# A change to a kernel

A Trainium2 kernel in Tile for eight cores. Each change is traced through the code before it is run; then its result is given, and at the end why.

## The inputs

From the reference program:

~~~python
D_MODEL = 1024
BATCH = 1
SEQ = 128
DEPTH = 2
DEC_BATCH = 1
DEC_SEQ = 256
PAST_LEN = 128
GRID_W = 64
HEAD_DIM = 64
WIDTH_A = D_MODEL // 2
N_HEADS_A = WIDTH_A // HEAD_DIM
WIDTH_B = D_MODEL // 4
N_GROUPS_B = 4
GROUP_B = WIDTH_B // N_GROUPS_B
WIDTH_C = D_MODEL // 4
N_GROUPS_C = 4
GROUP_C = WIDTH_C // N_GROUPS_C
CHUNK = 128
MIX_WIDTH = WIDTH_A + WIDTH_B + WIDTH_C
PROJ_WIDTH = 3 * WIDTH_A + WIDTH_B + 2 * WIDTH_C
WIN_ROWS_MAX = 8
WIN_COLS = 16
D_FF = ((8 * D_MODEL // 3 + 127) // 128) * 128
N_SUB = 3
EPS = 1e-6
NEG = -1e30
kernel_name = 'hybrid_natten_fnet_gmlp_diffusion_step'
_first_inputs = setup_float32
_narrow_inputs = setup_float32
~~~

The reference program's inputs, by name, type and shape, before any split over the cores:

~~~text
x_prompt: bfloat16 [1, 128, 1024]
x_sample: bfloat16 [1, 256, 1024]
cache_k: bfloat16 [1, 2, 128, 8, 64]
cache_v: bfloat16 [1, 2, 128, 8, 64]
c: bfloat16 [1, 1024]
c_ctx: bfloat16 [1024]
ada_w: bfloat16 [2, 1024, 9216]
ada_b: bfloat16 [2, 9216]
norm_pre: bfloat16 [2, 3, 1024]
norm_post: bfloat16 [2, 3, 1024]
ffn_w_in: bfloat16 [2, 2, 1024, 5632]
ffn_w_out: bfloat16 [2, 2, 2816, 1024]
w_in: bfloat16 [2, 1024, 2304]
w_out: bfloat16 [2, 1024, 1024]
rpb: bfloat16 [2, 8, 15, 31]
gmlp_norm: bfloat16 [2, 4, 64]
gmlp_w: bfloat16 [2, 4, 128, 128]
gmlp_b: bfloat16 [2, 4, 128]
~~~

## The kernel

This version passes the check below.

~~~python
import numpy as np
import ml_dtypes
import concourse.bass as bass
import concourse.tile as tile
from concourse import mybir
BF = mybir.dt.bfloat16
F32 = mybir.dt.float32
F16 = mybir.dt.float16
I32 = mybir.dt.int32
ALU = mybir.AluOpType
ACT = mybir.ActivationFunctionType
AX = mybir.AxisListType
ALL8 = ("core_a", "core_b", "hbm")
G8 = [list(range(8))]
NEG = -1e30
EPS = 1e-6
def input_shard_spec():
    return {
        "ffn_w_out": (None, None, ALL8, None),
        "cache_k": (None, None, None, ALL8, None),
        "cache_v": (None, None, None, ALL8, None),
        "rpb": (None, ALL8, None, None),
    }
def _consts():
    cols = {}
    parts = []
    pos = 0
    def put(name, arr):
        nonlocal pos
        a = np.zeros((128, arr.shape[1]), np.float64)
        a[: arr.shape[0]] = arr
        cols[name] = (pos, arr.shape[1])
        parts.append(a)
        pos += arr.shape[1]
    put("ident", np.eye(128))
    put("ones", np.full((128, 128), 1.0 / 1024.0))
    hi = np.float64(ml_dtypes.bfloat16(EPS))
    put("epsl", np.ones((2, 128)))
    put("epsr", np.array([[hi] * 16, [EPS - hi] * 16]))
    n = np.arange(128)
    ang = 2 * np.pi * np.outer(n, n) / 128
    put("cp", np.cos(ang) / np.sqrt(128.0))
    put("sp", -np.sin(ang) / np.sqrt(128.0))
    n = np.arange(256)
    ang = 2 * np.pi * np.outer(n, n) / 256
    c, s = np.cos(ang) / 16.0, -np.sin(ang) / 16.0
    for a in range(2):
        for b in range(2):
            put(f"c{a}{b}", c[a * 128 : a * 128 + 128, b * 128 : b * 128 + 128])
            put(f"s{a}{b}", s[a * 128 : a * 128 + 128, b * 128 : b * 128 + 128])
    j = np.arange(64)
    cs = np.clip(j - 8, 0, 48)
    m = np.where((j[None, :] >= cs[:, None]) & (j[None, :] < cs[:, None] + 16), 0.0, NEG)
    put("mask", np.tile(m, (2, 4)))
    big = np.concatenate(parts, axis=1).astype(ml_dtypes.bfloat16)
    n = np.arange(64)
    ang = 2 * np.pi * np.outer(n, n) / 64
    c, s = np.cos(ang) / 8.0, np.sin(ang) / 8.0
    ch = np.stack([np.concatenate([c[:, h * 32 : h * 32 + 32], s[:, h * 32 : h * 32 + 32]], axis=1) for h in range(2)])
    return big, cols, ch.astype(ml_dtypes.bfloat16)
def kernel(tc, ins, outs):
    nc = tc.nc
    PE, V, S = nc.tensor, nc.vector, nc.scalar
    big, CC, ch = _consts()
    NBIG = big.shape[1]
    big_d = nc.inline_tensor(big, name="cbig")
    ch_d = nc.inline_tensor(ch, name="cchan")
    scr = [nc.dram_tensor(f"rpbscr{l}", [64, 7, 128], BF) for l in range(2)]
    pid = nc.sync.partition_id()
    pg = nc.sync.snap(pid // 2)
    ph = nc.sync.snap(pid % 2)
    pools = []
    def pool(name, bufs=1, **kw):
        p = tc.tile_pool(name=name, bufs=bufs, **kw)
        pools.append(p)
        return p.__enter__()
    cp = pool("const")
    wp = pool("weights")
    sb = pool("work", 2)
    ps = pool("psum", 2, space=bass.MemoryType.PSUM)
    loads = []
    depth = [4]
    def load(out, in_):
        ins_ = nc.sync.dma_start(out=out, in_=in_)
        if len(loads) >= depth[0]:
            tc.add_manual_dep(
                ins_.ins, loads[-depth[0]].ins.name,
                mybir.DependencyInfo(mybir.DependencyClass.Sync, mybir.DependencyReason.DATA), reason="throttle")
        loads.append(ins_)
        return ins_
    rows = cp.tile([128, 4, 128], BF, name="rows")
    nc.gpsimd.dma_start(out=rows[0:8, 0, :], in_=ins["c_ctx"].rearrange("(k f) -> k f", f=128))
    nc.gpsimd.dma_start(out=rows[8:16, 0, :], in_=ins["c"].rearrange("o (k f) -> (o k) f", f=128))
    xtok = cp.tile([48, 1024], BF, name="xtok")
    apid = S.partition_id()
    S.dma_start(out=xtok[0:16, :], in_=ins["x_prompt"][0, bass.ds(apid * 16, 16), :])
    S.dma_start(out=xtok[16:32, :], in_=ins["x_sample"][0, bass.ds(apid * 16, 16), :])
    S.dma_start(out=xtok[32:48, :], in_=ins["x_sample"][0, bass.ds(apid * 16 + 128, 16), :])
    tiny = cp.tile([128, 1], F32, name="tiny")
    V.memset(tiny[:], 0.0)
    S.activation(tiny[:], tiny[:], ACT.Tanh)
    cst = cp.tile([128, NBIG], BF, name="cst")
    NB0 = CC["epsr"][0] + CC["epsr"][1]
    nc.sync.dma_start(out=cst[:, 0:NB0], in_=big_d[:, 0:NB0])
    def C(name, p=128):
        o, n = CC[name]
        return cst[0:p, o : o + n]
    ident = C("ident")
    ada = {}
    def load_ada(l, s):
        t = wp.tile([128, 8, 384], BF, name=f"ada{l}{s}", tag=f"ada{s}")
        src = ins["ada_w"][l].rearrange("(k p) n -> p k n", p=128)
        for hh in range(4):
            load(t[:, hh * 2 : hh * 2 + 2, :], src[:, hh * 2 : hh * 2 + 2, bass.ds(pid * 384 + s * 3072, 384)])
        ada[l, s] = t
    load_ada(0, 0)
    nc.gpsimd.dma_start(out=rows[0:48, 3, :], in_=ins["norm_pre"].rearrange("l s (k f) -> (l s k) f", f=128))
    nc.gpsimd.dma_start(out=rows[48:96, 3, :], in_=ins["norm_post"].rearrange("l s (k f) -> (l s k) f", f=128))
    for l in range(2):
        nc.gpsimd.dma_start(out=rows[0:72, 1 + l, :], in_=ins["ada_b"][l].rearrange("(t f) -> t f", f=128))
    w1, w2 = {}, {}
    def load_ffn(l, i):
        t = wp.tile([128, 2, 8, 352], BF, name=f"w1_{l}{i}")
        src = ins["ffn_w_in"][l, i].rearrange("(k p) n -> p k n", p=128)
        for gu in range(2):
            for hh in range(4):
                load(t[:, gu, hh * 2 : hh * 2 + 2, :], src[:, hh * 2 : hh * 2 + 2, bass.ds(pid * 352 + gu * 2816, 352)])
        w1[l, i] = t
        t = wp.tile([128, 3, 1024], BF, name=f"w2_{l}{i}")
        for kk in range(3):
            n = 128 if kk < 2 else 96
            load(t[0:n, kk, :], ins["ffn_w_out"][l, i, kk * 128 : kk * 128 + n, :])
        w2[l, i] = t
    wi, wo = {}, {}
    def load_mix(l):
        t = wp.tile([128, 8, 352], BF, name=f"wi{l}")
        src = ins["w_in"][l].rearrange("(k p) n -> p k n", p=128)
        for dst, n, off in (
            (64, 64, pid * 64), (128, 64, pid * 64 + 512), (0, 64, pg * 64 + 1536), (192, 64, pid * 64 + 1024),
            (256, 32, pid * 32 + 2048), (288, 32, pg * 64 + (1 - ph) * 32 + 2048), (320, 32, pid * 32 + 1792),
        ):
            load(t[:, :, dst : dst + n], src[:, :, bass.ds(off, n)])
        wi[l] = t
        t = wp.tile([128, 1024], BF, name=f"wo{l}")
        load(t[0:64, :], ins["w_out"][l, bass.ds(pid * 64, 64), :])
        load(t[64:96, :], ins["w_out"][l, bass.ds(pid * 32 + 512, 32), :])
        load(t[96:128, :], ins["w_out"][l, bass.ds(pid * 32 + 768, 32), :])
        wo[l] = t
    rp = cp.tile([64, 2, 7, 128], BF, name="rp")
    nc.gpsimd.memset(rp[:], 0.0)
    load_ffn(0, 0)
    load_ada(0, 1)
    for l in range(2):
        load(rp[:, l, :, 48:79], ins["rpb"][l, :, 4:11, :].to_broadcast([64, 7, 31]))
    load_mix(0)
    load(cst[:, NB0:NBIG], big_d[:, NB0:NBIG])
    chan = cp.tile([64, 64], BF, name="chan")
    load(chan[:], ch_d[bass.ds(ph, 1), :, :].rearrange("o p f -> (o p) f"))
    for l in range(2):
        load(scr[l][:, :, :], rp[:, l])
    gw = cp.tile([128, 2, 128], BF, name="gw")
    load(gw[:], ins["gmlp_w"][:, bass.ds(pg, 1), :, :].rearrange("l o p q -> p (l o) q"))
    gbr = cp.tile([2, 128], BF, name="gbr")
    load(gbr[:], ins["gmlp_b"][:, bass.ds(pg, 1), :].rearrange("l o p -> (l o) p"))
    gnb = cp.tile([128, 2, 32], BF, name="gnb")
    for l in range(2):
        load(gnb[:, l, :], ins["gmlp_norm"][l, bass.ds(pg, 1), bass.ds(ph * 32, 32)].to_broadcast([128, 32]))
    ck = cp.tile([128, 2, 64], BF, name="ck")
    load(ck[:], ins["cache_k"][0, :, :, 0, :].rearrange("l t d -> t l d"))
    cv = cp.tile([128, 2, 64], BF, name="cv")
    load(cv[:], ins["cache_v"][0, :, :, 0, :].rearrange("l t d -> t l d"))
    bias = cp.tile([128, 2, 2, 256], BF, name="bias")
    for l in range(2):
        for r in range(4):
            src = bass.AP(scr[l], (3 - r) * 128 + 63, [[895, 64], [128, 4], [1, 64]])
            load(bias[(r % 2) * 64 : (r % 2) * 64 + 64, l, r // 2, :].rearrange("p (a k) -> p a k", a=4), src)
    load_ada(0, 2)
    depth[0] = 3
    load_ffn(0, 1)
    for s in range(3):
        load_ada(1, s)
    depth[0] = 2
    load_ffn(1, 0)
    load_mix(1)
    load_ffn(1, 1)
    def pst(tag, shape, dtype=F32, bufs=None):
        return ps.tile(shape, dtype, name=tag, tag=tag, bufs=bufs)
    def coll(stream, dst, src, pattern, how):
        with tc.collective(replica_groups=G8, shared_outs=[dst], sems=1, stream=stream) as cc:
            inc = cc.remote_dma_broadcast_einops(dst, src, remote_sem=cc.sems[0], **{how: pattern})
            cc.wait_inc(cc.sems[0], inc, acquire=[dst])
    def allgather(stream, dst, src):
        coll(stream, dst, src, "R p f -> S p R f", "repeat")
    def a2a(stream, dst, src):
        coll(stream, dst, src, "R p S f -> S p R f", "rearrange")
    def transpose_to(src, n_in, n_out, tag="tp"):
        p = pst("sm", [128, 128], BF, 3)
        PE.transpose(p[0:n_out, 0:n_in], src, ident[0:n_in, 0:n_in])
        return p[0:n_out, 0:n_in]
    STR = ["P", "S1", "S2"]
    TYPE = {"P": 0, "S1": 1, "S2": 1}
    manual = tc.manual_schedule(engines={mybir.EngineType.PE, mybir.EngineType.DVE, mybir.EngineType.Activation})
    manual.__enter__()
    cT = cp.tile([128, 112], F32, name="cT")
    V.tensor_copy(cT[:, 0:16], transpose_to(rows[0:16, 0, :], 16, 128))
    th = cp.tile([128, 16], F32, name="cth")
    S.activation(th[:], cT[:, 0:16], ACT.Tanh, scale=0.5)
    cb0 = cp.tile([128, 16], F32, name="cb0")
    V.scalar_tensor_tensor(cb0[:], th[:], 1.0, cT[:, 0:16], ALU.add, ALU.mult)
    cb = cp.tile([128, 2, 8], F16, name="cb")
    V.tensor_scalar(cb[:].rearrange("p a k -> p (a k)"), cb0[:], 0.5, None, ALU.mult)
    coef = {}
    modown = cp.tile([128, 6, 6], F32, name="modown")
    modall0 = cp.tile([128, 8, 6], F32, name="modall0")
    modall1 = cp.tile([128, 8, 6], F32, name="modall1")
    modall2 = cp.tile([128, 8, 6], F32, name="modall2")
    modall = cp.tile([128, 8, 18], F32, name="modall")
    def ada_mm(l, s):
        p = pst("sm", [128, 3, 2], F32, 3)
        for k in range(8):
            for i in range(3):
                PE.matmul(
                    p[:, i, :], ada[l, s][:, k, i * 128 : i * 128 + 128], cb[:, :, k],
                    start=k == 0 and i == 0, stop=k == 7 and i == 2)
        V.tensor_copy(modown[:, l * 3 + s, :], p[:].rearrange("p i t -> p (i t)"))
    def make_coef(l, s):
        g = l * 3 + s
        m = cp.tile([128, 24, 2], F32, name=f"mod{l}{s}")
        src = (modall0, modall1, modall2)[g][:] if g < 3 else modall[:, :, (g - 3) * 6 : (g - 2) * 6]
        V.tensor_tensor(
            m[:].rearrange("p (r i) t -> p r i t", r=8), src.rearrange("p r (i t) -> p r i t", t=2),
            adab[:, l, s * 24 : s * 24 + 24].rearrange("p (r i) -> p r i", r=8).unsqueeze(3).to_broadcast([128, 8, 3, 2]), ALU.add)
        gm = cp.tile([128, 8, 2], F32, name=f"G{l}{s}")
        V.scalar_tensor_tensor(gm[:], m[:, 8:16, :], 1.0, npre[:, g, :].unsqueeze(2).to_broadcast([128, 8, 2]), ALU.add, ALU.mult)
        am = cp.tile([128, 8, 2], F32, name=f"A{l}{s}")
        V.scalar_tensor_tensor(
            am[:], m[:, 16:24, :], 1.0 if s == 1 else 0.5, npost[:, g, :].unsqueeze(2).to_broadcast([128, 8, 2]), ALU.mult, ALU.mult)
        coef[l, s] = (m, gm, am)
    def bc(ap, ty):
        return ap[:, :, ty : ty + 1].to_broadcast([128, 8, 16])
    def stats(sq):
        st = pst("sm", [128, 16], F32, 3)
        PE.matmul(st[:], C("epsl", 2), C("epsr", 2), start=True, stop=False)
        for k in range(8):
            PE.matmul(st[:], C("ones"), sq[:, k, :], start=False, stop=k == 7)
        return st
    def rsqrt_steps(out, v, tag):
        shp = list(v.shape)
        y = sb.tile(shp, F32, name="rs_y", tag="rs_y" + tag)
        a = sb.tile(shp, F32, name="rs_a", tag="rs_a" + tag)
        V.tensor_scalar(y[:].bitcast(I32), v.bitcast(I32), -0.5, float(0x5F1FFFF9), ALU.mult, ALU.add)
        yield
        for it, (c1, c2) in enumerate(((-0.703952253, 1.6819139), (-0.5, 1.5))):
            V.tensor_tensor(a[:], y[:], y[:], ALU.mult)
            yield
            V.scalar_tensor_tensor(a[:], a[:], c1, v, ALU.mult, ALU.mult)
            yield
            V.scalar_tensor_tensor(out if it else y[:], a[:], c2, y[:], ALU.add, ALU.mult)
            yield
    hall = {}
    parts = {}
    def rbc(r):
        return r[:].unsqueeze(1).to_broadcast([128, 8, 16])
    def wide(s, tag, dt=F32, bufs=1):
        return sb.tile([128, 8, 16], dt, name=tag, tag=tag + "_" + s, bufs=bufs)
    def PRE(s, l, j, lead=None):
        m, gm, am = coef[l, j]
        sq, xg = lead
        st = stats(sq)
        yield
        r = sb.tile([128, 16], F32, name="r", tag="r2" + s)
        yield from rsqrt_steps(r[:], st[:], s)
        t = wide(s, "hx")
        V.tensor_tensor(t[:], xg[:], rbc(r), ALU.mult)
        h = wide(s, "h", F16, 2)
        V.tensor_tensor(h[:], t[:], bc(m[:, 0:8, :], TYPE[s]), ALU.add)
        ha = sb.tile([128, 8, 8, 16], F16, name="ha", tag="ha_" + s)
        allgather(s, ha[:].rearrange("p r k t -> p r (k t)"), h[:].rearrange("p k t -> p (k t)"))
        hall[s] = ha
        yield
    def lead_of(s, l, j):
        sq = wide(s, "sq2", BF)
        S.activation(sq[:], x[s][:], ACT.Square)
        xg = wide(s, "xg")
        V.tensor_tensor(xg[:], x[s][:], bc(coef[l, j][1], TYPE[s]), ALU.mult)
        return sq, xg
    def NORM(s, l, j):
        ty = TYPE[s]
        rv = rvs[s]
        y = pst("sm", [128, 8, 16], F32, 3)
        for r in range(8):
            PE.matmul(y[:].rearrange("p k t -> p (k t)"), ident, rv[:, r, :], start=r == 0, stop=r == 7)
        sq = wide(s, "sq1", BF)
        S.activation(sq[:], y[:], ACT.Square)
        yield
        am = coef[l, j][2]
        ay = wide(s, "ay")
        V.tensor_tensor(ay[:], y[:], bc(am, ty), ALU.mult)
        yield
        st = stats(sq)
        yield
        r = sb.tile([128, 16], F32, name="r", tag="r1" + s)
        yield from rsqrt_steps(r[:], st[:], s)
        V.tensor_tensor(ay[:], ay[:], rbc(r), ALU.mult)
        nl, nj = (l, j + 1) if j < 2 else (l + 1, 0)
        xb = wide(s, "sq2", BF) if nl == 2 else x[s]
        V.tensor_tensor(xb[:], x[s][:], ay[:], ALU.add)
        if nl == 2:
            finish(s, xb)
            yield
            return
        lead = lead_of(s, nl, nj)
        yield
        yield from PRE(s, nl, nj, lead)
    rvs, last = {}, {}
    def OUT(s, kparts):
        part = sb.tile([128, 8, 8, 16], BF, name="part", tag="part_" + s, bufs=1)
        for b in range(2):
            o = pst("out", [128, 4, 128], F32, 2)
            for n, (w, a) in enumerate(kparts):
                for mm in range(4):
                    m0 = (b * 4 + mm) * 128
                    PE.matmul(o[:, mm, :], w[:, m0 : m0 + 128], a, start=n == 0 and mm == 0, stop=n == len(kparts) - 1 and mm == 3)
            S.activation(part[:, :, b * 4 : b * 4 + 4, :].rearrange("p s m t -> p m s t"), o[:].rearrange("p m (s t) -> p m s t", t=16), ACT.Copy)
            if b:
                rv = sb.tile([128, 8, 128], BF, name="rv", tag="rv_" + s, bufs=1)
                a2a(s, rv[:], part[:].rearrange("p s m t -> p s (m t)"))
                rvs[s] = rv
            yield
    def FFN(s, l, i):
        ha = hall[s]
        a = sb.tile([128, 3, 128], BF, name="act", tag="act")
        for mt in range(3):
            n = 128 if mt < 2 else 96
            p = pst("in", [128, 2, 128], F32, 3)
            for gu in range(2):
                for k in range(8):
                    PE.matmul(
                        p[0:n, gu, :].rearrange("p (r t) -> p r t", t=16), w1[l, i][:, gu, k, mt * 128 : mt * 128 + n],
                        ha[:, :, k, :], start=k == 0, stop=k == 7)
            th = sb.tile([128, 128], F32, name="th", tag="th")
            S.activation(th[0:n], p[0:n, 0], ACT.Tanh, scale=0.5)
            yield
            g = sb.tile([128, 128], F32, name="g", tag="g")
            last["g"] = V.scalar_tensor_tensor(g[0:n], th[0:n], 1.0, p[0:n, 0], ALU.add, ALU.mult)
            yield
            V.scalar_tensor_tensor(a[0:n, mt, :], p[0:n, 1], 0.5, g[0:n], ALU.mult, ALU.mult)
            yield
        yield from OUT(s, [(w2[l, i][0 : (128 if kk < 2 else 96), kk, :], a[0 : (128 if kk < 2 else 96), kk, :]) for kk in range(3)])
    def finish(s, xb):
        n = STR.index(s)
        p = pst("sm", [16, 8, 128], BF, 3)
        for k in range(8):
            PE.transpose(p[:, k, :], xb[:, k, :], ident)
        xo = sb.tile([16, 1024], BF, name="xo", tag="xo")
        pf = p[:].rearrange("p k f -> p (k f)")
        S.activation(xo[:, 0:512], pf[:, 0:512], ACT.Copy)
        V.tensor_copy(xo[:, 512:1024], pf[:, 512:1024])
        xa = xall[n * 16 : n * 16 + 16]
        allgather(s, xa, xo[:])
        dst = outs[0][0] if s == "P" else outs[1][0, (n - 1) * 128 : n * 128]
        nc.sync.dma_start(out=dst.rearrange("(r t) d -> t r d", t=16), in_=xa)
    KT, gwT, gb, kvall = {}, {}, {}, {}
    def mix_consts(l):
        KT[l] = cp.tile([64, 384], F16, name=f"KT{l}")
        S.activation(KT[l][:, 256:384], transpose_to(ck[:, l, :], 128, 64), ACT.Copy)
        gwT[l] = cp.tile([128, 128], BF, name=f"gwT{l}")
        S.activation(gwT[l][:], transpose_to(gw[:, l, :], 128, 128), ACT.Copy)
    def mix_bias(l):
        for q in range(2):
            V.tensor_tensor(bias[:, l, q, :], bias[:, l, q, :], C("mask"), ALU.add)
    def gb_consts():
        t = cp.tile([128, 2], F32, name="gbT")
        V.tensor_copy(t[:], transpose_to(gbr[0:2, :], 2, 128))
        gb[0], gb[1] = t[:, 0:1], t[:, 1:2]
    R = {}
    def MT(s, l):
        ha = hall[s]
        r = R[s] = {}
        p = pst("in", [128, 128], F32, 3)
        for k in range(8):
            PE.matmul(p[:].rearrange("p (r t) -> p r t", t=16), wi[l][:, k, 64:192], ha[:, :, k, :], start=k == 0, stop=k == 7)
        q = sb.tile([64, 128], F16, name="qT", tag="qT_" + s)
        S.activation(q[:], p[0:64, :], ACT.Copy, scale=0.125)
        if s == "P":
            kt = sb.tile([64, 128], F16, name="kTP", tag="kTP")
            kd = kt[:]
        else:
            o = 0 if s == "S1" else 128
            kd = KT[l][:, o : o + 128]
        S.activation(kd, p[64:128, :], ACT.Copy)
        r["q"], r["k"] = q, kd
        yield
        hk = sb.tile([128, 8, 128], F16, name="hk", tag="hk")
        V.tensor_copy(hk[:].rearrange("p k (r t) -> p k r t", t=16), ha[:].rearrange("p r k t -> p k r t"))
        yield
        pf = pst("in", [128, 128], F32, 3)
        for k in range(8):
            PE.matmul(pf[0:64, :].rearrange("p (r t) -> p r t", t=16), wi[l][:, k, 0:64], ha[:, :, k, :], start=k == 0, stop=k == 7)
        f = sb.tile([64, 128], BF, name="fT", tag="fT_" + s)
        S.activation(f[:], pf[0:64, :], ACT.Copy)
        r["f"] = f
        yield
        c0 = 128 if s == "P" else 192
        n = 352 - c0
        p = pst("in", [128, n], F32, 3)
        for k in range(8):
            PE.matmul(p[:], hk[:, k, :], wi[l][:, k, c0:352], start=k == 0, stop=k == 7)
        vo = n - 160
        z = p[:, vo + 64 : vo + 160]
        x2 = sb.tile([128, 96], F32, name="x2", tag="x2")
        S.activation(x2[:], z, ACT.Square)
        kv = sb.tile([128, 128], BF, name="kv", tag="kv_" + s)
        S.activation(kv[:, 64 - vo : 128], p[:, 0 : vo + 64], ACT.Copy)
        r["v"] = kv[:, 64:128]
        if s == "P":
            kvall[l] = cp.tile([128, 8, 128], BF, name=f"kvall{l}")
            allgather("kv", kvall[l][:], kv[:])
        r["z"], r["x2"] = z, x2
        r["ot"] = sb.tile([128, 128], BF, name="ot", tag="ot_" + s)
        yield
    def MG(s, l):
        r = R[s]
        z, x2, ot = r["z"], r["x2"], r["ot"]
        zh = sb.tile([128, 96], F32, name="zh", tag="zh")
        S.activation(zh[:], z, ACT.Copy, scale=0.5)
        V.tensor_scalar(x2[:], x2[:], 0.044715, 1.0, ALU.mult, ALU.add)
        V.tensor_tensor(x2[:], x2[:], z, ALU.mult)
        S.activation(x2[:], x2[:], ACT.Tanh, scale=0.7978845608028654)
        yield
        ge = sb.tile([128, 96], F32, name="ge", tag="ge")
        V.scalar_tensor_tensor(ge[:], x2[:], 1.0, zh[:], ALU.add, ALU.mult)
        yield
        bs = sb.tile([128, 6], F32, name="bs", tag="bs")
        V.bn_stats(bs[:], ge[:, 0:64])
        yield
        mv = sb.tile([128, 2], F32, name="mv", tag="mv")
        V.bn_aggr(mv[:], bs[:])
        yield
        v = sb.tile([128, 1], F32, name="gv", tag="gv")
        V.tensor_scalar(v[:], mv[:, 1:2], EPS, None, ALU.add)
        yield
        rr = sb.tile([128, 1], F32, name="grr", tag="grr")
        yield from rsqrt_steps(rr[:], v[:], "g")
        vc = sb.tile([128, 32], F32, name="vc", tag="vc")
        V.scalar_tensor_tensor(vc[:], ge[:, 0:32], mv[:, 0:1], gnb[:, l, :], ALU.subtract, ALU.mult)
        yield
        vn = sb.tile([128, 32], BF, name="vn", tag="vn")
        V.tensor_scalar(vn[:], vc[:], rr[:], None, ALU.mult)
        yield
        sp = pst("sm", [128, 32], F32, 3)
        PE.matmul(sp[:], gwT[l][:], vn[:], start=True, stop=True)
        V.scalar_tensor_tensor(ot[:, 96:128], sp[:], gb[l], ge[:, 64:96], ALU.add, ALU.mult)
        yield
    def MF(s, l):
        xc = sb.tile([128, 64], BF, name="xc", tag="xc_" + s)
        fp = pst("sm", [128, 64], F32, 3)
        PE.matmul(fp[:], R[s]["f"][:], chan[:], start=True, stop=True)
        S.activation(xc[:], fp[:], ACT.Copy)
        R[s]["xc"] = xc
    def MA(s, l):
        me = R[s]
        ot = me["ot"]
        if s == "P":
            keys, vs, nk = me["k"], [me["v"]], 1
        else:
            keys, vs, nk = KT[l][:], [R["S1"]["v"], R["S2"]["v"], cv[:, l, :]], 3
        sc = pst("in", [128, nk * 128], F32, 3)
        PE.matmul(sc[:], me["q"][:], keys, start=True, stop=s == "P")
        if s != "P":
            PE.matmul(sc[:, 0:256], ident, bias[:, l, 0 if s == "S1" else 1, :], start=False, stop=True)
        yield
        mx = sb.tile([128, 1], F32, name="mx", tag="mx")
        V.tensor_reduce(mx[:], sc[:], AX.X, ALU.max, negate=True)
        pr = sb.tile([128, nk * 128], BF, name="pr", tag="pr")
        rs = sb.tile([128, 1], F32, name="rsum", tag="rsum")
        S.activation(pr[:], sc[:], ACT.Exp, bias=mx[:], accum_out=rs[:])
        yield
        pt = pst("sm", [128, nk, 128], BF, 3)
        for n in range(nk):
            PE.transpose(pt[:, n, :], pr[:, n * 128 : n * 128 + 128], ident)
        yield
        pT = sb.tile([128, nk, 128], BF, name="pT", tag="pT")
        V.tensor_copy(pT[:], pt[:])
        ri = sb.tile([128, 1], F32, name="ri", tag="ri")
        V.reciprocal(ri[:], rs[:])
        yield
        o = pst("sm", [128, 64], F32, 3)
        for n in range(nk):
            PE.matmul(o[:], pT[:, n, :], vs[n], start=n == 0, stop=n == nk - 1)
        S.activation(ot[:, 0:64], o[:], ACT.Copy, scale=ri[:])
        yield
        fo = pst("sm", [128, 32], F32, 3)
        if s == "P":
            lst = [(C("cp"), me["xc"][:, 0:32]), (C("sp"), me["xc"][:, 32:64])]
        else:
            b = 0 if s == "S1" else 1
            lst = []
            for a, o_ in enumerate(("S1", "S2")):
                lst += [(C(f"c{a}{b}"), R[o_]["xc"][:, 0:32]), (C(f"s{a}{b}"), R[o_]["xc"][:, 32:64])]
        for n, (a, b_) in enumerate(lst):
            PE.matmul(fo[:], a, b_, start=n == 0, stop=n == len(lst) - 1)
        S.activation(ot[:, 64:96], fo[:], ACT.Copy)
        yield
        p = transpose_to(ot[:], 128, 128)
        yield
        oT = sb.tile([128, 128], BF, name="oT", tag="oT")
        V.tensor_copy(oT[:], p)
        yield
        yield from OUT(s, [(wo[l][:], oT[:])])
    xall = cp.tile([48, 8, 1024], BF, name="xall")
    def go(g, n=1):
        for _ in range(n):
            if g is not None:
                next(g, None)
    def mix(*gs):
        for _ in range(7):
            for g in gs:
                go(g)
    def slot(X, A, B, hook=None):
        go(X)
        go(B)
        go(B); go(X); go(B); go(X)
        go(X)
        go(A)
        go(B, 3); go(X); go(B); go(X); go(B)
        go(B)
        go(X)
        go(A, 2)
        go(X); go(A); go(X)
        go(A, 6)
        go(X, 2)
        if hook:
            hook()
        go(A)
    x = {}
    xp_ = pst("sm", [128, 8, 48], BF, 3)
    for k in range(8):
        PE.transpose(xp_[:, k, :], xtok[:, k * 128 : k * 128 + 128], ident[0:48, 0:48])
    for n, s in enumerate(STR):
        x[s] = cp.tile([128, 8, 16], F32, name=f"x_{s}")
        V.tensor_copy(x[s][:], xp_[:, :, n * 16 : n * 16 + 16])
    sqs = {}
    for s in STR:
        sqs[s] = wide(s, "sq2", BF)
        S.activation(sqs[s][:], x[s][:], ACT.Square)
    r0 = {s: sb.tile([128, 16], F32, name="r", tag="r2" + s) for s in STR}
    mix(*[rsqrt_steps(r0[s][:], stats(sqs[s])[:], s) for s in STR])
    xr = {}
    for s in STR:
        xr[s] = wide(s, "xg")
        V.tensor_tensor(xr[s][:], x[s][:], rbc(r0[s]), ALU.mult)
    ada_mm(0, 0)
    allgather("mod", modall0[:], modown[:, 0, :])
    V.tensor_copy(cT[:, 16:112], transpose_to(rows[0:96, 3, :], 96, 128))
    npre = cT[:, 16:64].rearrange("p (g k) -> p g k", k=8)
    npost = cT[:, 64:112].rearrange("p (g k) -> p g k", k=8)
    adab = cp.tile([128, 2, 72], F32, name="adab")
    for l in range(2):
        V.tensor_copy(adab[:, l, :], transpose_to(rows[0:72, 1 + l, :], 72, 128))
    make_coef(0, 0)
    for s in STR:
        t = wide(s, "hx")
        V.tensor_tensor(t[:], xr[s][:], bc(coef[0, 0][1], TYPE[s]), ALU.mult)
        h = wide(s, "h", F16, 2)
        V.tensor_tensor(h[:], t[:], bc(coef[0, 0][0][:, 0:8, :], TYPE[s]), ALU.add)
        ha = sb.tile([128, 8, 8, 16], F16, name="ha", tag="ha_" + s)
        allgather(s, ha[:].rearrange("p r k t -> p r (k t)"), h[:].rearrange("p k t -> p (k t)"))
        hall[s] = ha
    warm = pst("in", [128, 128], F32, 3)
    for _ in range(36):
        PE.matmul(warm[:], ident, ident, start=True, stop=True)
    N = {"S1": None, "S2": None}
    for l in range(2):
        e = FFN("P", l, 0)
        if l:
            slot(e, N["S2"], N["S1"])
        else:
            slot(e, None, None)
            ada_mm(0, 1)
            allgather("mod", modall1[:], modown[:, 1, :])
        N["P"] = NORM("P", l, 0)
        slot(FFN("S1", l, 0), N["P"], N["S2"], (lambda: make_coef(0, 1)) if l == 0 else None)
        N["S1"] = NORM("S1", l, 0)
        if l == 0:
            gb_consts()
            mix_consts(0)
        slot(FFN("S2", l, 0), N["S1"], N["P"])
        N["S2"] = NORM("S2", l, 0)
        P, S1, S2 = N["P"], N["S1"], N["S2"]
        p, q, r = MT("P", l), MT("S1", l), MT("S2", l)
        pg, qg, rg = MG("P", l), MG("S1", l), MG("S2", l)
        pa, qa, ra = MA("P", l), MA("S1", l), MA("S2", l)
        go(p, 2)
        go(S1)
        go(p)
        go(S1, 7)
        go(p)
        go(S2)
        go(S1)
        go(pa)
        go(S2)
        go(S2)
        go(pg)
        go(S2)
        go(pa)
        MF("P", l)
        for _ in range(4):
            go(S2); go(pg)
        go(pa)
        if l == 0:
            ada_mm(0, 2)
            allgather("mod", modall2[:], modown[:, 2, :])
        go(pa)
        go(S2, 2)
        go(S2)
        go(q, 3)
        go(S2)
        go(pa)
        go(q)
        for _ in range(7):
            go(S2); go(pg)
        go(S2)
        go(pg, 3)
        go(pa, 5)
        MF("S1", l)
        go(qg, 5)
        if l == 0:
            mix_bias(0)
            make_coef(0, 2)
        go(r, 3)
        go(qg, 3)
        P = N["P"] = NORM("P", l, 1)
        go(r)
        go(qg, 4)
        go(P)
        go(qa)
        go(ra)
        go(P, 2)
        go(qa)
        go(P, 2)
        MF("S2", l)
        go(ra)
        go(P, 2)
        go(qa, 2)
        go(P, 3)
        go(qg)
        go(ra, 2)
        go(P)
        go(qg, 2)
        go(qa, 4)
        go(P)
        go(rg)
        go(qa)
        go(P)
        go(qa)
        go(ra)
        for _ in range(4):
            go(P); go(rg)
        for _ in range(2):
            go(P); go(rg)
        go(P)
        X = FFN("P", l, 1)
        go(rg, 5)
        go(X)
        go(rg, 2)
        S1 = N["S1"] = NORM("S1", l, 1)
        go(S1)
        go(X, 2)
        go(rg)
        go(ra, 2)
        go(S1)
        go(X)
        go(ra)
        go(S1)
        go(S1); go(X); go(S1); go(X); go(S1, 5)
        go(ra, 2)
        go(S1)
        go(X)
        go(X, 2)
        go(X)
        go(S1)
        go(X)
        go(S1, 8)
        if l == 0:
            for j in range(3):
                ada_mm(1, j)
            allgather("mod", modall[:], modown[:, 3:6, :].rearrange("p g f -> p (g f)"))
        late = last["g"]
        S2 = N["S2"] = NORM("S2", l, 1)
        go(S2, 11)
        if l == 0:
            for j in range(3):
                make_coef(1, j)
        N["P"] = NORM("P", l, 2)
        slot(FFN("S1", l, 1), N["P"], N["S2"])
        N["S1"] = NORM("S1", l, 2)
        if l == 0:
            mix_consts(1)
            mix_bias(1)
        slot(FFN("S2", l, 1), N["S1"], N["P"] if l == 0 else None)
        N["S2"] = NORM("S2", l, 2)
    for l in range(2):
        for o in range(2):
            d = nc.sync.dma_start(out=outs[2 + o][0, l], in_=kvall[l][:, :, o * 64 : o * 64 + 64])
            tc.add_manual_dep(
                d.ins, late.ins.name,
                mybir.DependencyInfo(mybir.DependencyClass.Sync, mybir.DependencyReason.DATA), reason="late")
    go(N["S2"], 11)
    manual.__exit__(None, None, None)
    for p in reversed(pools):
        p.__exit__(None, None, None)
~~~

## The check

Each version is built for the chip and then run in the instruction-level simulator with its race detector on. The run must end, and the outputs must be finite and agree with the reference within bounds. A version can fail by a data race, a semaphore race, a deadlock, NaN or inf, wrong values, a read of memory that it has not written, or a refusal by the build. The simulator fills memory that was never written with NaN and refuses most reads of bytes that still belong to an earlier tile. Tile gives a tile its slot at its first write; tiles of one tag take their slots in the order in which the code first writes them, while other ready work may be reordered; a deadlock over slots is found when the kernel is built.

## Change 1, to the kernel above

~~~diff
--- before.py
+++ after.py
@@ -238,11 +238,13 @@
         coef[l, s] = (m, gm, am)
     def bc(ap, ty):
         return ap[:, :, ty : ty + 1].to_broadcast([128, 8, 16])
-    def stats(sq):
-        st = pst("sm", [128, 16], F32, 3)
-        PE.matmul(st[:], C("epsl", 2), C("epsr", 2), start=True, stop=False)
+    def stats(sq, out=None):
+        st = out
+        if st is None:
+            st = pst("sm", [128, 16], F32, 3)[:]
+        PE.matmul(st, C("epsl", 2), C("epsr", 2), start=True, stop=False)
         for k in range(8):
-            PE.matmul(st[:], C("ones"), sq[:, k, :], start=False, stop=k == 7)
+            PE.matmul(st, C("ones"), sq[:, k, :], start=False, stop=k == 7)
         return st
     def rsqrt_steps(out, v, tag):
         shp = list(v.shape)
@@ -260,7 +262,7 @@
     hall = {}
     parts = {}
     def rbc(r):
-        return r[:].unsqueeze(1).to_broadcast([128, 8, 16])
+        return (r if isinstance(r, bass.AP) else r[:]).unsqueeze(1).to_broadcast([128, 8, 16])
     def wide(s, tag, dt=F32, bufs=1):
         return sb.tile([128, 8, 16], dt, name=tag, tag=tag + "_" + s, bufs=bufs)
     def PRE(s, l, j, lead=None):
@@ -269,7 +271,7 @@
         st = stats(sq)
         yield
         r = sb.tile([128, 16], F32, name="r", tag="r2" + s)
-        yield from rsqrt_steps(r[:], st[:], s)
+        yield from rsqrt_steps(r[:], st, s)
         t = wide(s, "hx")
         V.tensor_tensor(t[:], xg[:], rbc(r), ALU.mult)
         h = wide(s, "h", F16, 2)
@@ -300,11 +302,13 @@
         st = stats(sq)
         yield
         r = sb.tile([128, 16], F32, name="r", tag="r1" + s)
-        yield from rsqrt_steps(r[:], st[:], s)
+        yield from rsqrt_steps(r[:], st, s)
         V.tensor_tensor(ay[:], ay[:], rbc(r), ALU.mult)
+        yield
         nl, nj = (l, j + 1) if j < 2 else (l + 1, 0)
         xb = wide(s, "sq2", BF) if nl == 2 else x[s]
         V.tensor_tensor(xb[:], x[s][:], ay[:], ALU.add)
+        yield
         if nl == 2:
             finish(s, xb)
             yield
@@ -377,6 +381,9 @@
     def MT(s, l):
         ha = hall[s]
         r = R[s] = {}
+        hk = sb.tile([128, 8, 128], F16, name="hk", tag="hk")
+        V.tensor_copy(hk[:].rearrange("p k (r t) -> p k r t", t=16), ha[:].rearrange("p r k t -> p k r t"))
+        yield
         p = pst("in", [128, 128], F32, 3)
         for k in range(8):
             PE.matmul(p[:].rearrange("p (r t) -> p r t", t=16), wi[l][:, k, 64:192], ha[:, :, k, :], start=k == 0, stop=k == 7)
@@ -390,9 +397,6 @@
             kd = KT[l][:, o : o + 128]
         S.activation(kd, p[64:128, :], ACT.Copy)
         r["q"], r["k"] = q, kd
-        yield
-        hk = sb.tile([128, 8, 128], F16, name="hk", tag="hk")
-        V.tensor_copy(hk[:].rearrange("p k (r t) -> p k r t", t=16), ha[:].rearrange("p r k t -> p k r t"))
         yield
         pf = pst("in", [128, 128], F32, 3)
         for k in range(8):
@@ -517,7 +521,7 @@
         for _ in range(7):
             for g in gs:
                 go(g)
-    def slot(X, A, B, hook=None):
+    def slot(X, A, B, hook=None, pre=None):
         go(X)
         go(B)
         go(B); go(X); go(B); go(X)
@@ -533,6 +537,8 @@
         if hook:
             hook()
         go(A)
+        go(pre)
+        go(A, 2)
     x = {}
     xp_ = pst("sm", [128, 8, 48], BF, 3)
     for k in range(8):
@@ -544,12 +550,9 @@
     for s in STR:
         sqs[s] = wide(s, "sq2", BF)
         S.activation(sqs[s][:], x[s][:], ACT.Square)
-    r0 = {s: sb.tile([128, 16], F32, name="r", tag="r2" + s) for s in STR}
-    mix(*[rsqrt_steps(r0[s][:], stats(sqs[s])[:], s) for s in STR])
-    xr = {}
-    for s in STR:
-        xr[s] = wide(s, "xg")
-        V.tensor_tensor(xr[s][:], x[s][:], rbc(r0[s]), ALU.mult)
+    st3 = pst("sm", [128, 3, 16], F32, 3)
+    for n, s in enumerate(STR):
+        stats(sqs[s], st3[:, n, :])
     ada_mm(0, 0)
     allgather("mod", modall0[:], modown[:, 0, :])
     V.tensor_copy(cT[:, 16:112], transpose_to(rows[0:96, 3, :], 96, 128))
@@ -558,6 +561,13 @@
     adab = cp.tile([128, 2, 72], F32, name="adab")
     for l in range(2):
         V.tensor_copy(adab[:, l, :], transpose_to(rows[0:72, 1 + l, :], 72, 128))
+    r3 = cp.tile([128, 3, 16], F32, name="r3")
+    for _ in rsqrt_steps(r3[:], st3[:], "i"):
+        pass
+    xr = {}
+    for s in STR:
+        xr[s] = wide(s, "xg")
+        V.tensor_tensor(xr[s][:], x[s][:], rbc(r3[:, STR.index(s), :]), ALU.mult)
     make_coef(0, 0)
     for s in STR:
         t = wide(s, "hx")
@@ -585,70 +595,84 @@
         if l == 0:
             gb_consts()
             mix_consts(0)
-        slot(FFN("S2", l, 0), N["S1"], N["P"])
-        N["S2"] = NORM("S2", l, 0)
-        P, S1, S2 = N["P"], N["S1"], N["S2"]
         p, q, r = MT("P", l), MT("S1", l), MT("S2", l)
         pg, qg, rg = MG("P", l), MG("S1", l), MG("S2", l)
         pa, qa, ra = MA("P", l), MA("S1", l), MA("S2", l)
+        slot(FFN("S2", l, 0), N["S1"], N["P"], pre=p)
+        N["S2"] = NORM("S2", l, 0)
+        P, S1, S2 = N["P"], N["S1"], N["S2"]
         go(p, 2)
         go(S1)
-        go(p)
         go(S1, 7)
         go(p)
         go(S2)
         go(S1)
+        go(pa, 2)
+        go(S2)
+        go(S2)
+        go(pg)
+        MF("P", l)
+        go(S2, 2)
+        go(pg)
+        go(S2)
+        go(pg)
+        go(S2)
+        go(pg)
         go(pa)
         go(S2)
-        go(S2)
         go(pg)
         go(S2)
         go(pa)
-        MF("P", l)
-        for _ in range(4):
-            go(S2); go(pg)
+        go(pg); go(S2)
+        go(pg); go(S2)
+        go(pg); go(S2)
+        go(pg); go(S2)
+        go(pg)
         go(pa)
         if l == 0:
             ada_mm(0, 2)
             allgather("mod", modall2[:], modown[:, 2, :])
-        go(pa)
+        go(q, 3)
+        go(S2)
+        go(q)
+        go(pg, 3)
+        go(S2)
+        go(pg)
+        go(S2, 4)
+        go(pg)
         go(S2, 2)
         go(S2)
-        go(q, 3)
-        go(S2)
-        go(pa)
-        go(q)
-        for _ in range(7):
-            go(S2); go(pg)
-        go(S2)
-        go(pg, 3)
         go(pa, 5)
         MF("S1", l)
-        go(qg, 5)
+        go(qg, 3)
+        go(r)
+        go(qg, 2)
+        go(r, 2)
         if l == 0:
             mix_bias(0)
             make_coef(0, 2)
-        go(r, 3)
-        go(qg, 3)
-        P = N["P"] = NORM("P", l, 1)
+        go(qg, 5)
         go(r)
-        go(qg, 4)
-        go(P)
         go(qa)
         go(ra)
-        go(P, 2)
+        P = N["P"] = NORM("P", l, 1)
+        go(P)
+        go(qg, 2)
         go(qa)
         go(P, 2)
+        go(qg, 2)
         MF("S2", l)
+        go(P, 2)
         go(ra)
         go(P, 2)
+        go(qg)
         go(qa, 2)
         go(P, 3)
-        go(qg)
+        go(qa)
+        go(P)
         go(ra, 2)
-        go(P)
-        go(qg, 2)
-        go(qa, 4)
+        go(P, 2)
+        go(qa, 3)
         go(P)
         go(rg)
         go(qa)
@@ -675,9 +699,12 @@
         go(S1)
         go(S1); go(X); go(S1); go(X); go(S1, 5)
         go(ra, 2)
-        go(S1)
-        go(X)
-        go(X, 2)
+        go(X)
+        go(S1)
+        go(X)
+        go(S1)
+        go(X)
+        go(S1)
         go(X)
         go(S1)
         go(X)
@@ -688,7 +715,7 @@
             allgather("mod", modall[:], modown[:, 3:6, :].rearrange("p g f -> p (g f)"))
         late = last["g"]
         S2 = N["S2"] = NORM("S2", l, 1)
-        go(S2, 11)
+        go(S2, 13)
         if l == 0:
             for j in range(3):
                 make_coef(1, j)
@@ -706,7 +733,7 @@
             tc.add_manual_dep(
                 d.ins, late.ins.name,
                 mybir.DependencyInfo(mybir.DependencyClass.Sync, mybir.DependencyReason.DATA), reason="late")
-    go(N["S2"], 11)
+    go(N["S2"], 13)
     manual.__exit__(None, None, None)
     for p in reversed(pools):
         p.__exit__(None, None, None)
~~~

### Trace

1. Hunks in order.
 - `stats(sq, out=None)` can write into a given AP and returns an AP.
 - `rbc` accepts an AP. PRE and NORM pass `st` instead of `st[:]`.
 - NORM gains two yields, after the `ay` multiply and after the `xb` add.
 - MT builds `hk` (tag "hk", 2 bufs) first instead of second.
 - `slot` gains `pre`, then `go(A, 2)`.
 - The start-up statistics use one PSUM tile `st3` (tag "sm") and one `r3`. The rsqrt moves after the `adab` transposes.
 - The mixer schedule of `go` calls is reordered.
 - The S1/X tail is reordered, and two `go(..., 11)` become 13.

2. AP plumbing. `st = pst(...)[:]` is an AP with a `shape`, so `list(v.shape)` and `v.bitcast(I32)` see what `st[:]` gave. `st3[:]` is [128,3,16], and y, a and `r3[:]` match it. The new tags rs_yi and rs_ai plus r3 cost about 1 KiB. `rbc(r3[:, n, :])` broadcasts [128,16] to [128,8,16]. All operands are VectorE, with one PSUM input each. Legal.

3. Do three groups in one bank of `st3` spoil each other? Each group starts with `start=True` and ends at `k == 7` before the next starts. The Trainium skill's PSUM page says that a first matmul clears written-bits over the bank, not data. Group 0's sums in columns 0-15 are finished when group 1 clears bits, so only bits are lost. Nothing accumulates there again. Closed.

4. Can `st3` starve the "sm" tag? It is held across `ada_mm`, the cT transpose and two adab transposes, and is read only afterwards on VectorE. If three slots rotated strictly, the first adab transpose would need st3's slot and its VectorE copy would precede the rsqrt: a cycle. Test against the code that passes: there S2's `st` is written at its go 3 and last read at go 9. Between lie fp (MF), pt (pa go 3) and the `ada_mm(0, 2)` tile, whose VectorE copy precedes go 9. Strict rotation would lock there, so a later tile may take any freed slot. With st3 in one slot, two others serve the short-lived tiles, each copied out before the next is needed. No cycle.

5. NORM count. Goes: 1 y/sq, 2 ay, 3 stats, 4-10 rsqrt, 11 multiply, 12 add, 13 lead, 14 stats, 15-21 rsqrt, 22 h and allgather. In `slot`, A gets 1+2+1+6+1+2 = 13 and B gets 1+1+1+3+1+1+1 = 9. 13+9 = 22. X gets 11, which is FFN's 9 plus OUT's 2. The `make_coef(0, 1)` hook precedes A's go 11, and the lead that reads coef[0,1] is go 13.

6. Final norms, nl == 2: go 12 writes xb, go 13 runs `finish`. P and S1 get 13 as A in the last two slots, and S2 gets `go(N["S2"], 13)`. All three output allgathers are issued.

7. Does `pre=p` read `hall["P"]` too early? In that slot B is N["P"], whose ninth go (22 overall) sets `hall["P"]` before `go(pre)`. MT's `ha = hall[s]` runs at the first go, so it gets the new tile. MT goes: 1 hk, 2 q/k, 3 f, 4 z/v. hk is written under its name before go 4 reads it.

8. Mixer, first part. `go(p, 2)` gives p 2,3. S1 14, then 15-21. p 4. S2 1. S1 22 sets `hall["S1"]`. pa 1,2 need k, v and q: present since p 4. S2 2,3. pg 1 reads z. MF("P") needs f from p 3.
 Then S2 4,5; pg 2; S2 6; pg 3; S2 7; pg 4; pa 3 (pt); S2 8; pg 5; S2 9 (last read of st); pa 4 (pt freed). "sm" holds at most two here, plus none unread.
 Four pg/S2 pairs: pg 6-9, S2 10-13; pg 10; pa 5. `ada_mm(0, 2)` finds free slots.

9. Middle part. q 1-3 after S1 22. S2 14, q 4, pg 11-13, S2 15, pg 14, S2 16-19, pg 15 writes ot[:,96:128], S2 20-22 sets `hall["S2"]`. `go(pa, 5)` is pa 6-10; pa 7 transposes ot after all three column ranges are written. pa 10 sets rvs["P"].
 MF("S1") needs q 3. qg 1-3, r 1, with the third hk taking P's buffer, whose last reader p 4 is earlier. qg 4,5; r 2,3; qg 6-10; r 4. qa 1 reads all of KT and S2's v: r 2 and r 4 precede.
 The "in" tag now holds z of S2, sc of S1 and sc of S2: three, full. The next "in" writer is X, after qa 2, ra 2 and rg 1 free them.

10. P = NORM("P", l, 1): 1; 2,3; 4,5; 6,7; 8-10; 11; 12,13; 14; 15; 16-19; 20,21; 22, all before X. qg: 10, then 11,12; 13,14; 15. qa: 1; 2; 3,4; 5; 6-8; 9; 10. qa 6 reads xc of S1 and S2, and MF("S2") is earlier; qa 7 follows qg 15. ra: 1; 2; 3,4; 5, later 6,7; 8; 9,10. rg: 1; 2-7; 8-12; 13,14; 15, ahead of ra 7. The lead at P 13 reads coef[l,2], made before P starts.
 Between P 3 and P 9 the "sm" tag carries st plus fp, sp and pt in turn: two live.

11. Tail. X 1; S1 1 (rvs["S1"] set at qa 10); X 2,3; S1 2; X 4; S1 3,4; X 5; S1 5; X 6; S1 6-10; then X 7, S1 11, X 8, S1 12, X 9, S1 13, X 10, S1 14, X 11, S1 15-22. y, ra 6's fo and ra 7's transpose live as two at most. `go(S2, 13)` then leaves 9 for the B role in `slot(FFN("S1", l, 1), ...)`.

12. Buffers of one: ay now spans goes 2-12 and xg 13-22, each per stream, with the next writer a later norm. mv, ge and vc of one stream end at go 15 before the next stream's second copy needs more than two buffers. Collectives keep their order kv, S1, mod, S2 on every core.

13. Every count closes at its full total. The riskiest new access is `st3` held over four later "sm" tiles; the two remaining slots, freed by copies that precede the rsqrt, close it. The early hk read is closed by B's 22nd go. The forecast is a pass.

Verdict before the run: it passes the check (chance of passing: 88 in 100).

### Result

The version passed the check.

## Why change 1 passed

A near version deadlocked:

~~~text
concourse.bass_interp.DeadlockException: Deadlock detected!
Tile sm_330 (needed by I-331, InstMatmult from kernel.py::222) is waiting for a slot of tag 'sm' (without tag= or offset=, a tile's tag is its name) of pool 'psum' (bufs=3); all of that tag's slots are held by sm_300, sm_310, sm_320.
Tile ada10_208 (needed by I-209, InstDMACopy from kernel.py::84) is waiting for a slot of tag 'ada0' of pool 'weights' (bufs=1); all of that tag's slots are held by ada00_122.
If the tiles on a line above must be live at the same time, raise bufs= for their tag or give some of them another tag.
[cut]
~~~

From that version to this one (the hunks that bear on the fault; 3 others are left out):

~~~diff
--- before.py
+++ after.py
@@ -239,9 +239,11 @@
     def bc(ap, ty):
         return ap[:, :, ty : ty + 1].to_broadcast([128, 8, 16])
-    def stats(sq):
-        st = pst("sm", [128, 16], F32, 3)
-        PE.matmul(st[:], C("epsl", 2), C("epsr", 2), start=True, stop=False)
+    def stats(sq, out=None):
+        st = out
+        if st is None:
+            st = pst("sm", [128, 16], F32, 3)[:]
+        PE.matmul(st, C("epsl", 2), C("epsr", 2), start=True, stop=False)
         for k in range(8):
-            PE.matmul(st[:], C("ones"), sq[:, k, :], start=False, stop=k == 7)
+            PE.matmul(st, C("ones"), sq[:, k, :], start=False, stop=k == 7)
         return st
     def rsqrt_steps(out, v, tag):
@@ -549,5 +551,7 @@
         sqs[s] = wide(s, "sq2", BF)
         S.activation(sqs[s][:], x[s][:], ACT.Square)
-    sts = {s: stats(sqs[s]) for s in STR}
+    st3 = pst("sm", [128, 3, 16], F32, 3)
+    for n, s in enumerate(STR):
+        stats(sqs[s], st3[:, n, :])
     ada_mm(0, 0)
     allgather("mod", modall0[:], modown[:, 0, :])
@@ -558,10 +562,11 @@
     for l in range(2):
         V.tensor_copy(adab[:, l, :], transpose_to(rows[0:72, 1 + l, :], 72, 128))
-    r0 = {s: sb.tile([128, 16], F32, name="r", tag="r2" + s) for s in STR}
-    mix(*[rsqrt_steps(r0[s][:], sts[s][:], s) for s in STR])
+    r3 = cp.tile([128, 3, 16], F32, name="r3")
+    for _ in rsqrt_steps(r3[:], st3[:], "i"):
+        pass
     xr = {}
     for s in STR:
         xr[s] = wide(s, "xg")
-        V.tensor_tensor(xr[s][:], x[s][:], rbc(r0[s]), ALU.mult)
+        V.tensor_tensor(xr[s][:], x[s][:], rbc(r3[:, STR.index(s), :]), ALU.mult)
     make_coef(0, 0)
     for s in STR:
~~~

The place most likely to break is the start-up statistics, now issued before `ada_mm(0, 0)` and the `cT` and `adab` transposes but read by `rsqrt_steps` only after them. Every one of those takes a tile of tag "sm", which has three slots.

The near version held three tiles there: `sts = {s: stats(sqs[s]) for s in STR}`. Its message lists sm_300, sm_310 and sm_320 as holding all slots while sm_330 waits for its first matmul. These are the three statistics tiles and the tile of `ada_mm(0, 0)`: line 222 of the message is the `PE.matmul` in `ada_mm`, and the numbers stand ten apart, one for a tile and nine for the matmuls of `stats`. The statistics are read by `mix(*[rsqrt_steps(r0[s][:], sts[s][:], s) for s in STR])`, placed after `ada_mm`. With `tc.manual_schedule` on PE, DVE and Activation the written order stays, so VectorE meets the copy into `modown` first and no slot can be freed. The waiting ada10_208 is likely a consequence: its slot holder ada00_122 is read by those blocked matmuls.

The passing version puts all three statistics in one tile, `st3 = pst("sm", [128, 3, 16], F32, 3)`, each written by `stats(sqs[s], st3[:, n, :])`. Two slots stay free for tiles that are copied out at once. Sharing the bank is sound because the three groups run one after another on disjoint columns, and the skill's PSUM page says the first matmul clears written-bits, not data.

The trace in hindsight. The forecast was right. Step 4 decided it, with step 3 for the shared bank.

Step 2 is loose in "with one PSUM input each": the product of `y` with itself and the multiplies by `r3` read no PSUM, so it should say at most one, which changes nothing.

Step 4's reading of slot reuse was inferred from the passing kernel; the result agrees that st3 can stay held. The result also settles the doubts on the early `hk` and the reordered mixer, as far as the simulator goes. Nothing was run on a chip.

To carry over. When a change moves the read of PSUM tiles past later allocations of the same tag under a manual schedule, count the tiles of that tag still unread at each new first write against its bufs; merging them into one tile is sound where the merged tile fits in one 2 KiB bank, their matmuls are on the same row tile and their accumulation groups run one after another on disjoint columns.
